# A change to a kernel

A Trainium2 kernel in raw Bass. Each change is traced through the code before it is run; then its result is given, and at the end why.

## The inputs

From the reference program:

~~~python
D_MODEL = 2048
BATCH = 1
SEQ = 256
DEPTH = 1
N_META = 16
CONV_CH = D_MODEL
CONV_WIDTH = 31
GLA_HEADS = 4
GLA_DK = D_MODEL // 2 // GLA_HEADS
GLA_DV = D_MODEL // GLA_HEADS
GLA_GATE_RANK = 16
GLA_TAU = 16.0
GLA_CHUNK = 64
PEER_HEADS = 8
PEER_NKEYS = 128
PEER_N = PEER_NKEYS * PEER_NKEYS
PEER_DK = 256
PEER_TOPK = 16
PEER_TOKEN_BLOCK = 128
EPS = 1e-6
COL_CONV = 2 * CONV_CH
COL_Q = GLA_HEADS * GLA_DK
COL_K = GLA_HEADS * GLA_DK
COL_V = GLA_HEADS * GLA_DV
COL_R = GLA_HEADS * GLA_DV
COL_A = GLA_GATE_RANK
COL_MERGE = 2 * D_MODEL
COL_TOTAL = COL_CONV + COL_Q + COL_K + COL_V + COL_R + COL_A + COL_MERGE
N_MEM = 256
N_MIXERS = 2
EXPAND = 2
INNER = EXPAND * D_MODEL
XA_HEADS = 4
XA_WIDTH = INNER // 4
XA_DIM = XA_WIDTH // XA_HEADS
MIX_WIDTH = INNER - XA_WIDTH
DN_HEAD_DIM = 128
DN_V_HEADS = MIX_WIDTH // DN_HEAD_DIM
DN_QK_HEADS = DN_V_HEADS // 2
DN_QK_WIDTH = DN_QK_HEADS * DN_HEAD_DIM
DN_CONV = 4
DN_CHUNK = 64
SB_HEAD_DIM = 128
SB_BLOCK = 128
def setup_inputs(seed=0):
    out = dict(first_inputs(seed))
    for name, value in second_inputs(seed + 1).items():
        if name != "x":
            out[name + "_2"] = value
    return out
def setup_inputs(seed=0):
    import zlib
    import numpy as np
    out = dict(_drawn_inputs(seed))
    spreads = {}
    factors = {'conv_ln_g': 2.966,
     'conv_ln_b': 3.087,
     'gla_norm_g': 3.449,
     'norm_g_2': 3.802,
     'mem_norm_g_2': 8.0,
     'xa_q_norm_g_2': 8.0,
     'xa_k_norm_g_2': 8.0,
     'dn_out_norm_g_2': 6.136}
    for name, (base, spread) in spreads.items():
        noise = np.random.default_rng([zlib.crc32(name.encode()), seed]).standard_normal(out[name].shape)
        drawn = base * np.exp(spread * noise) if base else spread * noise
        out[name] = __import__('jax').numpy.asarray(drawn.astype(out[name].dtype))
    for name, factor in factors.items():
        out[name] = (out[name] * factor).astype(out[name].dtype)
    return out
~~~

## The kernel

This version passes the check below. Parts that the changes do not touch are left out, as marked.

~~~python
import itertools
import math
from contextlib import ExitStack, contextmanager
import concourse.bass as bass
from concourse import mybir
F32 = mybir.dt.float32
U32 = mybir.dt.uint32
ALU = mybir.AluOpType
ACT = mybir.ActivationFunctionType
AX = mybir.AxisListType
ds = bass.ds
P = 128
D = 2048
# ... lines 14 to 17 left out
MT = TX // P
# ... lines 19 to 38 left out
PH, NKEY, PTOP = 8, 128, 16
CD = 1280
DH = 128
# ... lines 42 to 61 left out
def build(nc, a, out):
# ... lines 63 to 82 left out
    with outer:
# ... lines 84 to 89 left out
        iota = tensor("iota", [P, NKEY])
# ... lines 91 to 93 left out
        keyi = tensor("keyi", [P, 2, PTOP], U32)
        posi = tensor("posi", [P, 3, PTOP], U32)
        idx = tensor("idx", [P, MT * PH, PTOP], U32)
# ... lines 97 to 106 left out
        def load_panels(sp, source, turns, g0, first=1):
            if turns > first:
                with sp.Fori(first, turns) as i:
# ... lines 110 to 126 left out
        first = [x for j in range(KT) for x in (("a", j), ("b", j))]
        first += [("k", t) for t in range(NT)] + [("q", t) for t in range(NT)]
        first += [("v", t) for t in range(KT)] + [("r", t) for t in range(KT)]
        first += [x for t in range(KT) for x in (("m", t), ("y", t))]
        first += [x for t in range(KT) for x in (("g", t), ("o", t))]
        NF = len(first)
# ... lines 133 to 167 left out
        with phase() as c:
# ... lines 169 to 181 left out
            with nc.Block() as block:
# ... lines 183 to 202 left out
                def _(pool):
# ... lines 204 to 206 left out
                    nc.gpsimd.affine_select(out=ident[:, :], in_=ones[:, :], compare_op=ALU.is_equal, fill=0.0,
                                            base=0, pattern=[[-1, P]], channel_multiplier=1).then_inc(id_done, 1)
                    nc.gpsimd.iota(iota[:, :], [[1, NKEY]], base=0, channel_multiplier=0,
# ... lines 210 to 232 left out
                def _(pe):
                    at = [0]
                    def bank_free(n):
                        kind, t = first[n]
# ... lines 237 to 256 left out
                    def stream(upto):
                        for n in range(at[0], upto):
                            kind, t = first[n]
# ... lines 260 to 425 left out
                def _(act):
                    at = [2 * KT]
                    def evict_to(upto):
                        for n in range(at[0], upto):
                            kind, t = first[n]
# ... lines 431 to 452 left out
                    def fade(x, src, by):
                        nc.scalar.activation(x, src, ACT.Exp, scale=1.0 / GTAU).then_inc(by, 1)
# ... lines 455 to 461 left out
                    def o_norm(n):
# ... lines 463 to 468 left out
                        nc.scalar.activation(rsn[:, 0, :], ssn, ACT.Sqrt, bias=eps_c[:, :], scale=1.0 / GDV).then_inc(o_roots, 1)
                    def o_evict(n):
                        act.wait_ge(o_inv, n + 1)
                        for h in range(GH):
                            nc.scalar.activation(o_tok[:, h, :], PS[:, h, :], ACT.Copy, scale=rsn[:, 1, h:h + 1]).then_inc(o_out, 1)
# ... lines 474 to 480 left out
                    for m, rows in enumerate((P, P, NM)):
                        nc.scalar.activation(ss[0:rows, 1, m:m + 1], ss[0:rows, 0, m:m + 1], ACT.Sqrt,
                                             bias=eps_c[0:rows, :], scale=1.0 / D).then_inc(rt_done, 1)
                    act.wait_ge(par_in, 16)
                    for k in range(1, KT, 2):
                        act.wait_ge(tr, k + 1)
                        nc.scalar.activation(xT[:, k, :], PS[:, norm_bank(k), 0:T], ACT.Copy,
                                             scale=pcol("norm1_g", k)).then_inc(ev_act, 1)
# ... lines 489 to 495 left out
                    for half in range(2):
                        evict_to(34 + 2 * half)
                        tb, col, _ = PAR["b_alpha"]
                        for t in range(4 * half, 4 * half + 4):
                            act.wait_ge(z_ready, t + 1)
                            nc.scalar.activation(bT[:, t, :], PS[:, t % 4, 0:T], ACT.Identity,
                                                 bias=par[:, tb, col + t:col + t + 1]).then_inc(z_out, 1)
                    act.wait_ge(z_out, NT)
                    nc.scalar.activation(ls, bT, ACT.Abs).then_inc(lg, 1)
                    act.wait_ge(lg, 1)
                    nc.scalar.activation(ls, ls, ACT.Exp, scale=-1.0).then_inc(lg, 1)
                    act.wait_ge(lg, 2)
                    nc.scalar.activation(ls, ls, ACT.Ln, bias=1.0).then_inc(lg, 1)
# ... lines 509 to 522 left out
                    nc.scalar.activation(rstd, PS[:, 1, 0:TX], ACT.Sqrt, bias=eps_c[:, :], scale=1.0 / D).then_inc(root, 1)
                    evict_to(54)
                    act.wait_ge(normed, 1)
                    for k in range(KT):
                        nc.scalar.activation(conv_y[:, k, :], conv_y[:, k, :], ACT.Silu, bias=pcol("conv_ln_b", k),
                                             scale=pcol("conv_ln_g", k)).then_inc(conv_act, 1)
# ... lines 529 to 555 left out
                def _(dve):
                    at = [0]
                    def evict_to(upto):
                        for n in range(at[0], upto):
                            kind, t = first[n]
# ... lines 561 to 642 left out
                    nc.vector.tensor_tensor_reduce(out=S[:, 0:4, :].rearrange("p t n -> p (t n)"), in0=xtok[:, 1, :], in1=xtok[:, 1, :],
                                                   scale=1.0, scalar=0.0, op0=ALU.mult, op1=ALU.add,
# ... lines 645 to 663 left out
                    done = 0
                    tb, col, _ = PAR["conv_b"]
                    for g in range(KT // 2):
                        dve.wait_ge(glu, 2 * g + 2)
                        for tap in range(CONV_W):
                            for j in (2 * g, 2 * g + 1):
# ... lines 670 to 674 left out
                                else:
                                    dve.wait_ge(taps_done, done - 1)
# ... lines 677 to 679 left out
                                done += 1
# ... lines 681 to 737 left out
        HN, US, GS, VS, OS = MT * PH, 4, 4, 4, 4
        CG = D - CD
        h_tok = spot(0, MT, D)
        xn_tok = spot(4096, MT, D)
        xnT = spot(8192, KT, TX)
        W0 = ring[:, :, :, :].rearrange("p s k n -> p (s k n)").rearrange("p (i t) -> p i t", t=P)
        W1 = spot(4096, NKEY, P)
        weights_of = (W0, W1)
        Ug = spot(12544, US, D)
        mem_tok, kraw, grow = spot(16640, MT, D), spot(20736, 2 * PH, P), spot(33536, D)
        keyT, memT = spot(31488, 2 * PH, P), spot(27392, KT, TX)
        scores = (spot(33536, PH, 2 * NKEY), spot(25344, PH, 2 * NKEY))
        q2T = spot(22272, 2, 2, TX)
        first, second = spot(22272, OS, NKEY), spot(22272 + OS * NKEY, OS, NKEY)
        Vg = spot(23296, GS, CG)
        Vd = spot(23296 + GS * CG, VS, CD)
        assert 23296 + GS * CG + VS * CD <= 31488
        kx, vx = spot(31488, XH * XD // P, TX), spot(33536, MT, XH * XD)
        frow, junk, y_tok, xn2 = spot(4096, D), spot(8192, D), spot(12544, MT, D), spot(16640, MT, D)
        hT, x1 = xnT, h_tok
        _o = [20736]
        def piece(*shape):
            _o[0] += math.prod(shape)
            return spot(_o[0] - math.prod(shape), *shape)
        keys, wall, turned = piece(MT, 2, P), piece(MT, P), piece(3, P)
        ex, den, rden = piece(HN, PTOP), piece(HN), piece(HN)
        dots, gel, negmax = piece(2, PTOP), piece(PTOP), piece(HN)
        assert _o[0] <= 22272
        _o[0] = 23296
        sw2, cand, cand2 = piece(2, NKEY), piece(PTOP * PTOP), piece(PTOP * PTOP)
        val, idxf, posf, best = piece(2, PTOP), piece(2, PTOP), piece(2, PTOP), piece(HN, PTOP)
        hot, ssp, ssm = piece(2, PTOP, PTOP), piece(MT, 8), piece(2, MT)
        rs2, ssf = piece(2, MT), piece(6, MT)
        assert _o[0] <= 25344
        LOWEST = -3.0e38
        LINKS = 20
        WS = 5
        wts = ring[:, :, :, :].rearrange("p s k n -> p (s k n)")[:, 0:WS * KT * P].rearrange("p (s k n) -> p s k n", k=KT, n=P)
        wt_in = [sem(f"wt_in{s}") for s in range(WS)]
        ab_in = sem("wab_in")
# ... lines 778 to 795 stand in the diff
            vg_in = [sem(f"vg_in{s}") for s in range(GS)]
            vd_in = [sem(f"vd_in{s}") for s in range(VS)]
            with nc.Block() as block:
                @block.sync
                def _(sp):
                    for m in range(MT):
                        sp.dma_start(mem_tok[:, m, :], a["mem_2"][0, m * P:(m + 1) * P, :]).then_inc(m_in, 16)
                    load_panels(sp, wout_panel, 2, G_WO)
                    load_panels(sp, wq_panel, 2, G_WQ, 0)
                    load_turn(sp, kvk_panel, 0, G_KK)
                    load_turn(sp, kvv_panel, 0, G_KV)
                    sp.wait_ge(found, HN)
                    sp.wait_ge(tile_ready, KV_END)
                    for i in range(NKEY):
                        if i >= VS:
                            sp.wait_ge(vd_used, i - VS + 1)
                        sp.dma_start(Vd[:, i % VS, :], a["peer_vd"][i * P:(i + 1) * P, :]).then_inc(vd_in[i % VS], 16)
                        if i == 80:
                            sp.wait_ge(vd_used, 32)
                            sp.dma_start(frow, a["normf_g"].unsqueeze(0).broadcast_to([P, D])).then_inc(f_in, 16)
                            sp.dma_start(wab, a["dn_ab"]).then_inc(ab_in, 16)
                    for s in range(WS):
                        sp.wait_ge(vd_used, min(16 * (s + 1), NKEY - 1))
                        sp.dma_start(wts[:, s, :, :], a["dn_tiles"][48 + s]).then_inc(wt_in[s], 16)
                @block.gpsimd
                def _(pool):
                    for m in range(MT):
                        nc.gpsimd.dma_start(h_tok[:, m, :], a["x"][0, m * P:(m + 1) * P, :]).then_inc(x_in, 16)
                    for n, name in enumerate(("peer_k1", "peer_k2")):
                        nc.gpsimd.dma_start(kraw[:, n * PH:(n + 1) * PH, :],
                                            a[name][0].rearrange("h n d -> n h d")).then_inc(k_in, 16)
                    nc.gpsimd.dma_start(grow, a["norm2_g"][0:1, :].broadcast_to([P, D])).then_inc(g_in, 16)
                    for n in range(HN):
                        pool.wait_ge(found, n + 1)
                        for j in range(PTOP):
                            at = n * PTOP + j
                            if at >= US:
                                pool.wait_ge(u_used, at - US + 1)
                                pool.sem_inc(pool_step, 1)
# ... lines 835 to 844 stand in the diff
                            nc.gpsimd.indirect_dma_start(
                                Vg[:, at % GS, :], None, a["peer_vg"],
                                bass.IndirectOffsetOnAxis(ap=idx[:, n, j:j + 1], axis=0)).then_inc(vg_in[at % GS], 16)
                    pool.wait_ge(x_in, 32)
                    pool.wait_ge(k_in, 32)
                    pool.wait_ge(g_in, 16)
                @block.tensor
                def _(pe):
                    def h_transposes(p):
                        pe.wait_ge(h_added, 2 * p + 2)
                        if p == 0:
                            pe.wait_ge(kt_out, 1)
                        elif p >= 2:
                            pe.wait_ge(ht_out, 2 * p - 2)
                        for k in range(2):
                            for m in range(MT):
                                last = nc.tensor.transpose(PS[:, 4 + p % 2, k * TX + m * P:k * TX + (m + 1) * P],
                                                           h_tok[:, m, p * PW + k * P:p * PW + (k + 1) * P], ident[:, :])
                        last.then_inc(ht_done, 1)
                    def mem_transposes(n):
                        pe.wait_ge(m_scaled, MT)
                        if n == 0:
                            pe.wait_ge(kt_out, 1)
                        elif n >= 2:
                            pe.wait_ge(mt_out, 2 * n - 2)
                        for k in range(2):
                            for m in range(MT):
                                last = nc.tensor.transpose(PS[:, 6 + n % 2, k * TX + m * P:k * TX + (m + 1) * P],
                                                           mem_tok[:, m, (2 * n + k) * P:(2 * n + k + 1) * P], ident[:, :])
                        last.then_inc(mt_done, 1)
                    for p in range(2 * RING):
                        s = p % RING
                        pe.wait_ge(slot_loaded[s], 16 * (G_WO // RING + 1 + p // RING))
                        for m in range(MT):
                            n = MT * p + m
                            if n >= 4:
                                pe.wait_ge(h_added, n - 3)
# ... lines 882 to 885 left out
                        if p == 0:
                            pe.wait_ge(k_in, 32)
                            for n in range(2 * PH):
# ... lines 889 to 896 left out
                    def score_products(h):
# ... lines 898 to 903 left out
                        for m in range(MT):
                            for side in range(2):
                                last = nc.tensor.matmul(PS[:, 4 + h % 2, (2 * m + side) * NKEY:(2 * m + side + 1) * NKEY],
                                                        q2T[:, h % 2, side, m * P:(m + 1) * P], keyT[:, side * PH + h, :],
                                                        start=True, stop=True)
                        last.then_inc(sc_done, 1)
                    for h in range(PH):
# ... lines 911 to 929 left out
                    score_products(PH - 1)
                    pe.wait_ge(mt_out, KT)
                    for s in range(RING):
                        pe.wait_ge(slot_loaded[s], 16 * (G_KK // RING + 1))
                        for h in range(TPP):
                            t = s * TPP + h
                            if t < 4:
                                pe.wait_ge(q_out, 2 * PH - 3 + t)
                            else:
                                pe.wait_ge(kk_taken, t - 3)
# ... lines 940 to 943 left out
                    for s in range(RING):
                        pe.wait_ge(slot_loaded[s], 16 * (G_KV // RING + 1))
                        for m in range(MT):
                            t = s * MT + m
                            if t < 4:
                                pe.wait_ge(kk_taken, TPI - 3 + t)
                            else:
                                pe.wait_ge(kv_taken, t - 3)
                            for k in range(KT):
                                last = nc.tensor.matmul(PS[:, t % 4, 0:PW], memT[:, k, m * P:(m + 1) * P], ring[:, s, k, :],
                                                        start=(k == 0), stop=(k == KT - 1))
                            last.then_inc(tile_ready, 1)
                    def pick_transposes(m):
                        pe.wait_ge(found, PH * (m + 1))
                        if m == 0:
                            pe.wait_ge(sc_out, 2 * PH)
                        else:
                            pe.wait_ge(it_out, m)
                        for side in range(2):
                            nc.tensor.transpose(PS[:, 5, side * P:(side + 1) * P], keys[:, m, side, :], ident[:, :])
                        pe.wait_ge(w_ready, PH * (m + 1))
                        nc.tensor.transpose(PS[:, 5, 2 * P:3 * P], wall[:, m, :], ident[:, :]).then_inc(it_done, 1)
                    def dense(i, m):
                        pe.wait_ge(vd_in[i % VS], 16 * (i // VS + 1))
                        if i == 0:
                            pe.wait_ge(w_out, NKEY // 4 * (m + 1))
                            if m == 0:
                                pe.wait_ge(kv_taken, TPI)
                                pe.wait_ge(sc_out, 2 * PH)
                        for at in range(0, CD, BANK):
                            w = min(BANK, CD - at)
                            to = PS[:, 2 * m + at // BANK, :] if w == BANK else PS[:, 4 + m, 0:w]
                            last = nc.tensor.matmul(to, weights_of[m][:, i, :], Vd[:, i % VS, at:at + w],
                                                    start=(i == 0), stop=(i == NKEY - 1))
                        return last
                    for m in range(MT):
                        pick_transposes(m)
                        for t in range(P):
# ... lines 982 to 988 stand in the diff
                            if m and t % 32 == 31:
                                dense(t // 32, 0)
                    for i in range(NKEY):
                        if i >= VS:
                            dense(i, 0)
                        last = dense(i, 1)
                        if i < NKEY - 1:
                            last.then_inc(vd_used, 1)
                        else:
                            last.then_inc(y_dense, 1)
                    for m in range(MT):
                        pe.wait_ge(xn2_ready, m + 1)
                        if m == 0:
                            pe.wait_ge(y_added, 2 * MT)
                        for k in range(KT):
                            last = nc.tensor.transpose(PS[:, k // 2, (k % 2) * TX + m * P:(k % 2) * TX + (m + 1) * P],
                                                       xn2[:, m, k * P:(k + 1) * P], ident[:, :])
                            if m and k % 2:
                                last.then_inc(nt_done, 1)
                @block.scalar
                def _(act):
                    def h_evict(p):
                        act.wait_ge(ht_done, p + 1)
                        for k in range(2):
                            nc.scalar.activation(xnT[:, 2 * p + k, :], PS[:, 4 + p % 2, k * TX:(k + 1) * TX], ACT.Copy,
                                                 scale=pcol("norm2_g", 2 * p + k)).then_inc(ht_out, 1)
                    def h_square(p):
                        for m in range(MT):
                            act.wait_ge(h_added, 2 * p + m + 1)
                            nc.scalar.activation(xn_tok[:, m, p * PW:(p + 1) * PW], h_tok[:, m, p * PW:(p + 1) * PW], ACT.Square,
                                                 accum_out=ssp[:, m, p:p + 1]).then_inc(h_squares, 1)
                    def mem_evict(n):
                        act.wait_ge(mt_done, n + 1)
                        for k in range(2):
                            nc.scalar.activation(memT[:, 2 * n + k, :], PS[:, 6 + n % 2, k * TX:(k + 1) * TX], ACT.Copy,
                                                 scale=pcol("mem_norm_g_2", 2 * n + k)).then_inc(mt_out, 1)
                    for p in range(2 * RING):
                        if p == 1:
# ... lines 1027 to 1033 left out
                            nc.scalar.activation(ssm[:, 1, :], ssm[:, 0, :], ACT.Sqrt, bias=eps_c[:, :], scale=1.0 / D).then_inc(m_roots, 1)
                        if p == 2:
                            act.wait_ge(m_scale, 1)
                            for m in range(MT):
                                nc.scalar.activation(mem_tok[:, m, :], mem_tok[:, m, :], ACT.Copy,
                                                     scale=ssm[:, 0, m:m + 1]).then_inc(m_scaled, 1)
                        if p:
                            h_evict(p - 1)
                            if p >= 4:
                                mem_evict(2 * (p - 4))
                                mem_evict(2 * (p - 4) + 1)
                        if p < 2 * RING - 1:
                            h_square(p)
                    h_evict(2 * RING - 1)
                    h_square(2 * RING - 1)
                    act.wait_ge(h_sum, 1)
                    nc.scalar.activation(rs2[:, 1, :], rs2[:, 0, :], ACT.Sqrt, bias=eps_c[:, :], scale=1.0 / D).then_inc(h_roots, 1)
                    def score_evict(h):
                        act.wait_ge(sc_done, h + 1)
                        if h == 0:
                            act.wait_ge(h_scale, 1)
                            act.wait_ge(xn_done, MT)
                        for m in range(MT):
                            nc.scalar.activation(scores[m][:, h, :], PS[:, 4 + h % 2, m * 2 * NKEY:(m + 1) * 2 * NKEY], ACT.Copy,
                                                 scale=rs2[:, 0, m:m + 1]).then_inc(sc_out, 1)
                    def gates(n):
                        act.wait_ge(max_ready, n + 1)
                        nc.scalar.activation(ex[:, n, :], best[:, n, :], ACT.Exp, bias=negmax[:, n:n + 1],
                                             accum_out=den[:, n:n + 1]).then_inc(exp_ready, 1)
                    def gelu(n):
                        act.wait_ge(u_used, PTOP * (n + 1))
                        if n:
                            act.wait_ge(w_ready, n)
                        nc.scalar.activation(gel, dots[:, n % 2, :], ACT.Gelu).then_inc(gelu_ready, 1)
                    def w_evict(g):
                        m, t = divmod(4 * g, P)
                        act.wait_ge(oh_used, 4 * g + 4)
                        nc.scalar.activation(weights_of[m][:, :, t:t + 4].rearrange("p i t -> p t i"),
                                             PS[:, 6 + g % 2, :].rearrange("p (t i) -> p t i", i=NKEY), ACT.Copy).then_inc(w_out, 1)
# ... lines 1073 to 1080 stand in the diff
                            if h >= 2:
                                act.wait_ge(sc_done, h - 1)
                            nc.scalar.activation(q2T[:, h % 2, side, :], PS[:, (2 * h + side) % 4, 0:TX], ACT.Copy).then_inc(q_out, 1)
                            if h and side == 0:
                                score_evict(h - 1)
                        if h in (4, 6):
                            gates(h // 2 - 2)
# ... lines 1088 to 1096 stand in the diff
                                nc.scalar.activation(kx[:, t, :], PS[:, t % 4, 0:TX], ACT.Copy).then_inc(kk_taken, 1)
                        if n in (4, 5):
                            for t in range(4 * (n - 4), 4 * (n - 3)):
                                act.wait_ge(tile_ready, TPI + TPP * G_KV + t + 1)
# ... lines 1101 to 1115 stand in the diff
                    for m in range(MT):
                        act.wait_ge(y_added, 2 * m + 2)
                        if m:
                            act.wait_ge(f_squares, 2)
                        total(0, h_tok, m)
                        act.wait_ge(f_squares, 2 * m + 1)
                        nc.scalar.activation(ssf[:, 2, m:m + 1], ssf[:, 0, m:m + 1], ACT.Sqrt, bias=eps_c[:, :], scale=1.0 / D).then_inc(f_roots, 1)
                        act.wait_ge(y_ready, m + 1)
                        total(1, y_tok, m)
                        act.wait_ge(f_chain, 3 * m + 2)
                        nc.scalar.activation(ssf[:, 4, m:m + 1], ssf[:, 1, m:m + 1], ACT.Sqrt, bias=eps_c[:, :], scale=1.0 / D).then_inc(f_roots, 1)
                    for k in range(1, KT, 4):
                        act.wait_ge(nt_done, k // 2 + 1)
                        for j in (k - 1, k):
                            nc.scalar.activation(hT[:, j, :], PS[:, j // 2, (j % 2) * TX:(j % 2 + 1) * TX], ACT.Copy,
                                                 scale=pcol("norm_g_2", j)).then_inc(nt_out, 1)
                @block.vector
                def _(dve):
                    dve.wait_ge(x_in, 32)
                    for p in range(2 * RING):
                        if p == 2:
                            dve.wait_ge(m_roots, 1)
                            nc.vector.reciprocal(ssm[:, 0, :], ssm[:, 1, :]).then_inc(m_scale, 1)
                        for m in range(MT):
                            dve.wait_ge(tile_ready, TPI + TPP * G_WO + MT * p + m + 1)
                            hc = h_tok[:, m, p * PW:(p + 1) * PW]
                            nc.vector.tensor_tensor(hc, hc, PS[:, (MT * p + m) % 4, 0:PW], ALU.add).then_inc(h_added, 1)
                    dve.wait_ge(h_squares, 4 * RING)
                    nc.vector.tensor_reduce(rs2[:, 0, :], ssp, axis=AX.X, op=ALU.add).then_inc(h_sum, 1)
                    dve.wait_ge(h_roots, 1)
                    nc.vector.reciprocal(rs2[:, 0, :], rs2[:, 1, :]).then_inc(h_scale, 1)
                    dve.wait_ge(h_scale, 1)
                    dve.wait_ge(g_in, 16)
                    for m in range(MT):
                        nc.vector.scalar_tensor_tensor(xn_tok[:, m, :], h_tok[:, m, :], rs2[:, 0, m:m + 1], grow,
                                                       ALU.mult, ALU.mult).then_inc(xn_done, 1)
                    def search(n):
                        m, h = divmod(n, PH)
# ... lines 1154 to 1177 left out
                            yield from top16(val[:, side, :], keyi[:, side, :], src[:, side, :], sw2[:, side, :])
                        dve.wait_ge(chain, at[0])
                        then(nc.vector.tensor_copy(idxf, keyi[:, :, :]))
                        then(nc.vector.tensor_tensor(cand.rearrange("p (a b) -> p a b", b=PTOP),
                                                     val[:, 0, :].unsqueeze(2).broadcast_to([P, PTOP, PTOP]),
                                                     val[:, 1, :].unsqueeze(1).broadcast_to([P, PTOP, PTOP]), ALU.add))
                        yield
                        dve.wait_ge(chain, at[0])
                        yield from top16(best[:, n, :], posi[:, 0, :], cand, cand2)
                        dve.wait_ge(chain, at[0])
                        nc.vector.tensor_scalar(negmax[:, n:n + 1], best[:, n, 0:1], -1.0, None, ALU.mult).then_inc(max_ready, 1)
                        then(nc.vector.tensor_scalar(posi[:, 1, :], posi[:, 0, :], 4, None, ALU.logical_shift_right))
                        then(nc.vector.tensor_scalar(posi[:, 2, :], posi[:, 0, :], PTOP - 1, None, ALU.bitwise_and))
                        yield
                        dve.wait_ge(chain, at[0])
                        then(nc.vector.tensor_copy(posf, posi[:, 1:3, :]))
                        dve.wait_ge(chain, at[0])
                        then(nc.vector.tensor_tensor(hot, posf.unsqueeze(3).broadcast_to([P, 2, PTOP, PTOP]),
                                                     iota[:, 0:PTOP].unsqueeze(1).unsqueeze(1).broadcast_to([P, 2, PTOP, PTOP]),
                                                     ALU.is_equal))
                        yield
                        dve.wait_ge(chain, at[0])
                        then(nc.vector.tensor_tensor(hot, hot, idxf.unsqueeze(2).broadcast_to([P, 2, PTOP, PTOP]), ALU.mult))
                        yield
                        dve.wait_ge(chain, at[0])
                        picked = keys[:, m, :, h * PTOP:(h + 1) * PTOP]
                        then(nc.vector.tensor_reduce(picked, hot, axis=AX.X, op=ALU.add))
                        yield
                        dve.wait_ge(chain, at[0])
                        nc.vector.scalar_tensor_tensor(idx[:, n, :], picked[:, 0, :], float(NKEY), picked[:, 1, :],
                                                       ALU.mult, ALU.add).then_inc(found, 1)
                        assert at[0] == LINKS * (n + 1), at
                    def weights(n):
                        m, h = divmod(n, PH)
                        dve.wait_ge(exp_ready, n + 1)
                        nc.vector.reciprocal(rden[:, n:n + 1], den[:, n:n + 1]).then_inc(den_ready, 1)
                        dve.wait_ge(den_ready, n + 1)
# ... lines 1215 to 1229 stand in the diff
                    for n in range(HN):
                        runs = beside.get(n, ())
                        steps = itertools.chain.from_iterable(search(later) for later in runs)
                        for j in range(PTOP):
                            at = n * PTOP + j
                            dve.wait_ge(u_in[at % US], 16 * (at // US + 1))
                            nc.vector.tensor_tensor_reduce(out=Ug[:, at % US, :], in0=Ug[:, at % US, :],
                                                           in1=xn_tok[:, n // PH, :], scale=1.0, scalar=0.0, op0=ALU.mult,
                                                           op1=ALU.add, accum_out=dots[:, n % 2, j:j + 1]).then_inc(u_used, 1)
                            if j == 2 and n:
# ... lines 1240 to 1253 stand in the diff
                            at = n * PTOP + j
                            hc = h_tok[:, m, CD:D]
                            dve.wait_ge(vg_in[at % GS], 16 * (at // GS + 1))
                            if at:
                                dve.wait_ge(vg_used, at)
                            nc.vector.scalar_tensor_tensor(hc, Vg[:, at % GS, :], wall[:, m, h * PTOP + j:h * PTOP + j + 1], hc,
                                                           ALU.mult, ALU.add).then_inc(vg_used, 1)
                    dve.wait_ge(y_dense, 1)
                    dve.wait_ge(f_in, 16)
                    def add_dense(m):
                        hc = h_tok[:, m, 0:2 * BANK]
                        nc.vector.tensor_tensor(hc, hc, PS[:, 2 * m:2 * m + 2, :].rearrange("p b n -> p (b n)"),
                                                ALU.add).then_inc(y_added, 1)
                        hc, w = h_tok[:, m, 2 * BANK:CD], CD - 2 * BANK
                        nc.vector.tensor_tensor(hc, hc, PS[:, 4 + m, 0:w], ALU.add).then_inc(y_added, 1)
                        dve.wait_ge(y_added, 2 * m + 2)
                    def scaled(m):
                        nc.vector.tensor_tensor(y_tok[:, m, :], h_tok[:, m, :], frow, ALU.mult).then_inc(y_ready, 1)
                    def row_sums(m):
                        dve.wait_ge(f_roots, 2 * m + 1)
                        nc.vector.reciprocal(ssf[:, 3, m:m + 1], ssf[:, 2, m:m + 1]).then_inc(f_chain, 1)
                        dve.wait_ge(f_chain, 3 * m + 1)
                        dve.wait_ge(f_squares, 2 * m + 2)
                        nc.vector.scalar_tensor_tensor(ssf[:, 1, m:m + 1], ssf[:, 1, m:m + 1], ssf[:, 3, m:m + 1], ssf[:, 3, m:m + 1],
                                                       ALU.mult, ALU.mult).then_inc(f_chain, 1)
                    def second_norm(m):
                        dve.wait_ge(f_roots, 2 * m + 2)
                        nc.vector.reciprocal(ssf[:, 5, m:m + 1], ssf[:, 4, m:m + 1]).then_inc(f_chain, 1)
                        dve.wait_ge(f_chain, 3 * m + 3)
                        nc.vector.tensor_scalar(xn2[:, m, :], y_tok[:, m, :], ssf[:, 3, m:m + 1], ssf[:, 5, m:m + 1], ALU.mult,
                                                ALU.mult).then_inc(xn2_ready, 1)
                    add_dense(0)
                    scaled(0)
                    add_dense(1)
                    row_sums(0)
                    scaled(1)
# ... lines 1290 to 1334 left out
        before = [{kind: sum(1 for x in tiles[:n] if x[0] == kind) for kind in "xcz"} for n in range(NTILE + 1)]
# ... lines 1336 to 1339 left out
        for i in range(NG):
# ... lines 1341 to 1346 left out
            at = done = 0
            for name, n in inner:
                at += n
                upto = total * at // weight
                plan += [(f"g{i}{name}", upto - done)]
                done = upto
# ... lines 1353 to 1382 left out
        SC, XS = DH ** -0.5, XD ** -0.5
# ... lines 1384 to 1395 left out
        with phase() as c:
# ... lines 1397 to 1410 left out
            with nc.Block() as block:
# ... lines 1412 to 1691 left out
                def _(act):
# ... lines 1693 to 1713 left out
                    def norm_roots(n):
                        _, per, scale, _ = norm_jobs[n]
# ... lines 1716 to 1719 left out
                        nc.scalar.activation(rtj[:, 0:w, :], PS[:, 0:w // 2, :].rearrange("p b (t n) -> p (b t) n", n=TX),
                                             ACT.Sqrt, bias=eps_c[:, :], scale=scale).then_inc(roots, 1)
# ... lines 1722 to 1728 left out
                    def out_roots(i):
# ... lines 1730 to 1732 left out
                        nc.scalar.activation(rto[:, :, :], PS[:, 4:6, :].rearrange("p b (t n) -> p (b t) n", n=TX), ACT.Sqrt,
                                             bias=eps_c[:, :], scale=1.0 / DH).then_inc(o_roots, 1)
# ... lines 1735 to 1741 left out
                    nc.scalar.activation(abT[:, 0, :], abT[:, 0, :], ACT.Identity, bias=hlog[:, 1:2]).then_inc(bchain, 1)
                    act.wait_ge(bchain, 1)
                    nc.scalar.activation(tmpa, abT[:, 0, :], ACT.Abs).then_inc(bchain, 1)
                    act.wait_ge(bchain, 2)
                    nc.scalar.activation(tmpa, tmpa, ACT.Exp, scale=-1.0).then_inc(bchain, 1)
                    act.wait_ge(bchain, 3)
                    nc.scalar.activation(tmpa, tmpa, ACT.Ln, bias=1.0).then_inc(bchain, 1)
# ... lines 1749 to 1760 left out
                    for h in range(XH):
                        for m in range(MT):
                            n = MT * h + m
                            act.wait_ge(mx, 2 * MT * (h + 1))
                            nc.scalar.activation(xs[:, n, :], PS[:, 4, m * TX:(m + 1) * TX], ACT.Exp,
                                                 bias=red[:, 1, n:n + 1], scale=XS, accum_out=red[:, 2, n:n + 1]).then_inc(e_done, 1)
# ... lines 1767 to 2033 left out
    for at, w in ((C_MERGE, w_co), (C_MERGE + D, w_go)):
# ... lines 2035 to 2039 left out
    for name, (t, at, rows) in PAR.items():
# ... lines 2041 to 2057 left out
~~~

## The check

Each version is built for the chip and then run in the instruction-level simulator with its race detector on. The run must end, and the outputs must be finite and agree with the reference within bounds. A version can fail by a data race, a semaphore race, a deadlock, NaN or inf, wrong values, a read of memory that it has not written, or a refusal by the build. The simulator fills memory that was never written with NaN and refuses most reads of bytes that still belong to an earlier tile.

## Change 1, to the kernel above

~~~diff
--- before.py
+++ after.py
@@ -778,18 +778,24 @@
         wab = spot(4096 + 3328, KT, 2 * VH)
         beside = {0: (2, 3), 1: (4, 5), 2: (6, 7)}
         beside.update({n: (n + 5,) for n in range(3, HN - 5)})
-        FIRST_HOT = 12
+        FIRST_HOT = PH + 1
+        STEPS = (HN - FIRST_HOT) * PTOP
+        def hot_tokens(at):
+            s = at - FIRST_HOT * PTOP
+            return range(s * P // STEPS, (s + 1) * P // STEPS) if s >= 0 else range(0)
         with phase() as c:
             (x_in, g_in, k_in, m_in, f_in, kt_tr, kt_out, h_added, h_squares, ht_done, ht_out, m_squares, m_roots,
              m_scale, m_scaled, mt_done, mt_out, h_sum, h_roots, h_scale, xn_done, q_out, sc_done, sc_out, chain, max_ready,
-             exp_ready, found, den_ready, u_used, gelu_ready, w_ready, kk_taken, kv_taken, it_done, it_out, oh_ready, oh_used, w_done,
+             exp_ready, found, den_ready, u_used, gelu_ready, w_ready, kk_taken, kv_taken, it_done, it_out, hot_pool, hot_abs, hot_act,
+             hot_dve, oh_used, w_done,
              w_out, vd_used, vg_used, y_dense, y_added, f_squares, f_roots, f_scale, y_ready, f_chain, xn2_ready, nt_done,
              nt_out, pool_step, dve_step, pe_step) = (sem("p_" + n) for n in (
                 "x_in", "norm2_in", "keys_in", "mem_in", "normf_in", "keys_transposed", "keys_out", "h_added", "h_squares",
                 "h_transposed", "h_transposed_out", "mem_squares", "mem_roots", "mem_scale", "mem_scaled", "mem_transposed", "mem_out", "h_sum",
                 "h_roots", "h_scale", "xn_done", "q_out", "scores_done", "scores_out", "search_chain", "max_ready", "exp_ready",
                 "found", "den_ready", "u_used", "gelu_ready", "weights_ready", "kk_taken", "kv_taken", "picks_transposed",
-                "picks_out", "onehot_ready", "onehot_used", "scatter_done", "scatter_out", "vd_used", "vg_used", "y_dense",
+                "picks_out", "onehot_pool", "onehot_distance", "onehot_act", "onehot_dve", "onehot_used", "scatter_done",
+                "scatter_out", "vd_used", "vg_used", "y_dense",
                 "y_added", "f_squares", "f_roots", "f_scale", "y_ready", "f_chain", "xn2_ready", "xn2_transposed", "hT_out", "pool_step",
                 "dve_step", "pe_step"))
             u_in = [sem(f"u_in{s}") for s in range(US)]
@@ -835,10 +841,22 @@
                             nc.gpsimd.indirect_dma_start(
                                 Ug[:, at % US, :], None, a["peer_u"][0],
                                 bass.IndirectOffsetOnAxis(ap=idx[:, n, j:j + 1], axis=0)).then_inc(u_in[at % US], 16)
+                            for t in hot_tokens(at):
+                                pool.wait_ge(it_out, 1)
+                                if t >= OS:
+                                    pool.wait_ge(oh_used, t - OS + 1)
+                                nc.gpsimd.tensor_scalar(first[:, t % OS, :], iota[:, :], turned[:, 0, t:t + 1],
+                                                        turned[:, 2, t:t + 1], ALU.is_equal, ALU.mult).then_inc(hot_pool, 1)
                     pool.wait_ge(exp_ready, HN)
                     for n in range(HN):
                         for j in range(PTOP):
                             at = n * PTOP + j
+                            if at == GS:
+                                for t in range(P, MT * P):
+                                    pool.wait_ge(it_out, MT)
+                                    pool.wait_ge(oh_used, t - OS + 1)
+                                    nc.gpsimd.tensor_scalar(second[:, t % OS, :], iota[:, :], turned[:, 1, t - P:t - P + 1],
+                                                            None, ALU.is_equal).then_inc(hot_pool, 1)
                             if at >= GS:
                                 pool.wait_ge(vg_used, at - GS + 1)
                                 pool.sem_inc(pool_step, 1)
@@ -982,7 +1000,11 @@
                             n = m * P + t
                             if t % 4 == 0 and n >= 8:
                                 pe.wait_ge(w_out, n // 4 - 1)
-                            pe.wait_ge(oh_ready, n + 1)
+                            pe.wait_ge(hot_pool, n + 1)
+                            if m == 0:
+                                pe.wait_ge(hot_act, n + 1)
+                            else:
+                                pe.wait_ge(hot_dve, t + 1)
                             last = nc.tensor.matmul(PS[:, 6 + (n // 4) % 2, (t % 4) * P:(t % 4 + 1) * P], second[:, n % OS, :],
                                                     first[:, n % OS, :], start=True, stop=True)
                             last.then_inc(oh_used, 1)
@@ -1073,8 +1095,18 @@
                     def picks_evict(m):
                         act.wait_ge(it_done, m + 1)
                         if m:
-                            act.wait_ge(oh_ready, P * m)
+                            act.wait_ge(hot_pool, P)
+                            act.wait_ge(hot_act, P)
                         nc.scalar.activation(turned, PS[:, 5, 0:3 * P].rearrange("p (a n) -> p a n", n=P), ACT.Copy).then_inc(it_out, 1)
+                    def second_hot(t):
+                        act.wait_ge(it_out, 1)
+                        if t >= OS:
+                            act.wait_ge(oh_used, t - OS + 1)
+                        nc.scalar.activation(second[:, t % OS, :], iota[:, :], ACT.Abs, bias=turned[:, 1, t:t + 1],
+                                             scale=-1.0).then_inc(hot_abs, 1)
+                        act.wait_ge(hot_abs, t + 1)
+                        nc.scalar.activation(second[:, t % OS, :], second[:, t % OS, :], ACT.Relu, bias=1.0,
+                                             scale=-1.0).then_inc(hot_act, 1)
                     for h in range(PH):
                         for side in range(2):
                             act.wait_ge(tile_ready, TPI + TPP * G_WQ + 2 * h + side + 1)
@@ -1088,9 +1120,6 @@
                     score_evict(PH - 1)
                     done = 2
                     for n in range(HN):
-                        for later in beside.get(n, ()):
-                            gates(later)
-                            done += 1
                         if n in (2, 3):
                             for t in range(4 * (n - 2), 4 * (n - 1)):
                                 act.wait_ge(tile_ready, TPI + TPP * G_KK + t + 1)
@@ -1101,15 +1130,20 @@
                                 act.wait_ge(found, PH)
                                 nc.scalar.activation(vx[:, t % MT, (t // MT) * PW:(t // MT + 1) * PW], PS[:, t % 4, 0:PW],
                                                      ACT.Copy).then_inc(kv_taken, 1)
-                        if n == FIRST_HOT - 2:
+                        if n == PH:
                             picks_evict(0)
-                        if n >= FIRST_HOT:
-                            for g in range(8 * (n - FIRST_HOT), 8 * (n - FIRST_HOT) + 8):
-                                w_evict(g)
+                        for j in range(PTOP):
+                            for t in hot_tokens(n * PTOP + j):
+                                second_hot(t)
+                                if t % 4 == 3 and t > 3:
+                                    w_evict(t // 4 - 1)
+                        for later in beside.get(n, ()):
+                            gates(later)
+                            done += 1
                         gelu(n)
                     assert done == HN
                     picks_evict(1)
-                    for g in range(P // 4, MT * P // 4):
+                    for g in range(P // 4 - 1, MT * P // 4):
                         w_evict(g)
                     def total(n, src, m):
                         nc.scalar.activation(junk, src[:, m, :], ACT.Square, accum_out=ssf[:, n, m:m + 1]).then_inc(f_squares, 1)
@@ -1215,15 +1249,13 @@
                         dve.wait_ge(gelu_ready, n + 1)
                         nc.vector.scalar_tensor_tensor(wall[:, m, h * PTOP:(h + 1) * PTOP], gel, rden[:, n:n + 1], ex[:, n, :],
                                                        ALU.mult, ALU.mult).then_inc(w_ready, 1)
-                    def one_hots(n):
+                    def first_hot(n):
                         m, t = divmod(n, P)
                         if t == 0:
                             dve.wait_ge(it_out, m + 1)
-                        if n >= OS:
-                            dve.wait_ge(oh_used, n - OS + 1)
-                        nc.vector.tensor_scalar(second[:, n % OS, :], iota[:, :], turned[:, 1, t:t + 1], None, ALU.is_equal)
+                        dve.wait_ge(oh_used, n - OS + 1)
                         nc.vector.tensor_scalar(first[:, n % OS, :], iota[:, :], turned[:, 0, t:t + 1], turned[:, 2, t:t + 1],
-                                                ALU.is_equal, ALU.mult).then_inc(oh_ready, 1)
+                                                ALU.is_equal, ALU.mult).then_inc(hot_dve, 1)
                     for n in range(2):
                         for _ in search(n):
                             pass
@@ -1240,14 +1272,11 @@
                                 weights(n - 1)
                             for _ in range(len(runs) + (j % 4 == 3)):
                                 next(steps, None)
-                            if n >= FIRST_HOT:
-                                for t in range(2):
-                                    one_hots(2 * (at - FIRST_HOT * PTOP) + t)
                         for _ in steps:
                             pass
                     weights(HN - 1)
                     for n in range(P, MT * P):
-                        one_hots(n)
+                        first_hot(n)
                     for n in range(HN):
                         m, h = divmod(n, PH)
                         for j in range(PTOP):
~~~

### Trace

1. Hunks in order.
- Setup: `FIRST_HOT` 12 to 9, `STEPS = 7*16 = 112`, `hot_tokens(at)`; `oh_ready` replaced by `hot_pool`, `hot_abs`, `hot_act`, `hot_dve`.
- Pool, U loop: writes `first[:, t % OS]` from `turned` rows 0 and 2.
- Pool, V loop: at `at == GS`, writes `second` for tokens 128..255 from `turned` row 1.
- PE: waits on `hot_pool` plus `hot_act` (m=0) or `hot_dve` (m=1).
- Act: `picks_evict` waits; new `second_hot`; gates moved later in the trip; `picks_evict(0)` at n=8; `w_evict` interleaved; tail starts at g=31.
- DVE: `first_hot` only for tokens 128..255; the hot calls in the dots loop are removed.

2. Names. The tuple unpacks 13+13+13+3+12+4 = 58 semaphores. The strings count 9+9+9+8+7+4+10+2 = 58, and the order agrees around the new ones (`picks_out`, `onehot_pool`, `onehot_distance`, `onehot_act`, `onehot_dve`, `onehot_used`). No printed line still names `oh_ready`. Net growth is three semaphores; the total held across phases is not printed.

3. Token coverage. at=144: s=0, range(0,1). at=150: s=6, range(6,8). at=159: s=15, 1920//112=17 to 2048//112=18, so token 17. at=255: s=111, 14208//112=126 to 128, tokens 126 and 127. Consecutive ranges share endpoints, so all 128 tokens occur once, in order. Below 144 the range is empty. Pool and Act use the same function.

4. Values. Abs gives |-iota + turned1|; Relu gives relu(1 - that). Indices are integers in fp32, so the result is 1 on equality and 0 elsewhere, as `is_equal` gives. The in-place Relu reads the Abs output on one engine; is it ordered? `act.wait_ge(hot_abs, t + 1)` stands between them. `bias=1.0` is a float form the kernel already passes for Ln. The Trainium skill's ScalarE page says relu and abs are in every table set, so no missing function arises.

5. Operands on Pool: `iota`, `turned` and `first` are SBUF, so its ban on PSUM is not touched. Scalars are fp32 [P,1]. Each core reads only its own partitions of data written by Act, so the skill's warning about cross-core Pool reads does not apply. On whether Pool accepts `tensor_scalar` with `is_equal` then `mult`, the Trainium skill does not say; that remains a residual risk.

6. Slots 0..3, first use. `first` is 22272..22784 and `second` 22784..23296, over `q2T` and part of `kraw`. Could PE still read `q2T`? Both writers wait `it_out >= 1`, from `picks_evict(0)` after `it_done >= 1`, which PE raises after all score products. PE matmuls complete in program order, so those reads are over, and so are the `kraw` transposes.

7. Slot reuse, t=4: both writers wait `oh_used >= 1`, so token 0's matmul is complete. Middle, t=64: `oh_used >= 61`, token 60. PE at token n waits `hot_pool >= n+1` and `hot_act >= n+1`, each with a single in-order source. At n=128 writers swap: Pool writes `second[0]` after `oh_used >= 125`, and token 124's matmul had waited for Act's write of that slot. DVE's `first[0]` waits 125 likewise, after Pool's write. The swap is ordered through PE. Last: token 255 waits `oh_used >= 252`.

8. `turned` overwrite. `picks_evict(1)` writes it while Pool may still read m=0 columns? `act.wait_ge(hot_pool, P)` needs all 128 Pool ops; `hot_act >= 128` covers Act's own Abs reads, since each Relu waits for its Abs. New readers take `it_out >= 2`: Pool by `wait_ge(it_out, MT)`, DVE at t=0. That closes both directions.

9. PSUM banks 6 and 7. t=7 runs `w_evict(0)`, t=11 `w_evict(1)`, t=127 `w_evict(30)`; the tail runs 31..63, so each group once. PE at n=8 waits `w_out >= 1` before rewriting bank 6; n=12 waits 2; n=128 waits 31, available before the tail; n=132 waits 32, from `w_evict(31)`. While Act reads bank 6, PE is confined to bank 7. Group 31 has m=0 by divmod(124,128), so it goes to W0.

10. W0 lies on `ring` and is now written sooner. Are panels still being read? `w_evict` waits `oh_used`, and PE issues hot matmuls after every panel product. W1 covers `xn_tok` and most of `Ug`; `w_evict(32)` follows `gelu(15)`, which waits `u_used >= 256`. The dots are finished.

11. Deadlock at the start. Act at n=8 waits `it_done`; PE needs `w_ready >= 8`, that is `weights(7)` at DVE n=8, j=2, which needs `gelu(7)`, issued by Act in the previous trip, and exps from `gates(7)` at n=2. `found >= 8` comes from the searches beside n=0..2. PE's kk and kv products need Act's evictions at n=2..5. All precede n=8. DVE needs U rows to at=130, and Pool's first hot wait comes only after DMA 144 is issued.

12. Deadlock within n=9. Act runs tokens 0..17 after `gelu(8)` (`u_used >= 144`, available). Pool issues U DMA `at` before its tokens, then waits `oh_used`. Token 12 on Pool needs `oh_used >= 9`, so token 8, so `w_out >= 1`, which Act raises after `second_hot(7)`, needing `oh_used >= 4`. Every edge goes to a smaller token. DVE in trip n needs only `gelu(n-1)` and earlier exps, never Act's trip n tokens, so `u_used` keeps moving. `gates(14)` now follows the tokens; its `max_ready` comes from DVE, and `weights(14)` comes only in DVE trip 15. At at=255 Pool waits `oh_used >= 124`, reached from Act's trip 15 before `gelu(15)`. The early gates wait on searches that DVE advances without waiting on that trip's Act. The search's opening lines are left out; in the printed part its waits are on `chain`.

13. Deadlock in the V phase. Pool passes `exp_ready >= 16`, issues four Vg DMAs, then builds 128 one-hots before waiting `vg_used`. DVE makes its 128 `first` rows before any Vg use. Neither needs the other except through PE. Inside m=1 PE's `dense(0, 0)` waits `w_out >= 32`, given by `w_evict(31)`, right after `picks_evict(1)`; `dense(0..3)` needs four Vd slots, loaded without waiting `vd_used`. No cycle.

14. Early Vg writes at 23296..26368 cover `hot`, `val`, `best` and part of `scores[1]`. `found >= 16` was waited by Pool in the U loop and `exp_ready >= 16` covers `best` after the gates move. The removed DVE hot calls took their `oh_used` waits away, but in that loop DVE now touches neither one-hot buffer; `wall` and `keys` writes for m=1 are disjoint from the m=0 transposes.

15. Forecast: no fault was found. The riskiest new access is Pool's read of `turned` against its rewrite, closed by `act.wait_ge(hot_pool, P)`; next is the writer swap at token 128, closed by `oh_used >= 125`. Remaining doubt is the builder's acceptance of the Pool comparison and the semaphore total. The version is expected to pass.

Verdict before the run: it passes the check (chance of passing: 84 in 100).

### Result

The version passed the check. It also gave the right result on a Trainium2 chip.

## Why change 1 passed

A near version deadlocked:

~~~text
DeadlockException: Deadlock detected!
simulate(): machine quiescent with 22 timeline(s) still parked — deadlock:
  core 0 I-12109: parked on SemWait { wait: SyncWait { sync_type: semaphore, id: 136, ant_name: Some("p_max_ready"), wait_mode: sem_ge_imm, wait_value: Some(15), wait_reg: None }, receive_overhead_ns: 8 }
  core 0 I-14108: parked on SemWait { wait: SyncWait { sync_type: semaphore, id: 170, ant_name: Some("u_in1"), wait_mode: sem_ge_imm, wait_value: Some(608), wait_reg: None }, receive_overhead_ns: 7 }
[cut]
~~~

From that version to this one:

~~~diff
--- before.py
+++ after.py
@@ -1121,7 +1121,4 @@
                     done = 2
                     for n in range(HN):
-                        for later in beside.get(n, ()):
-                            gates(later)
-                            done += 1
                         if n in (2, 3):
                             for t in range(4 * (n - 2), 4 * (n - 1)):
@@ -1141,4 +1138,7 @@
                                 if t % 4 == 3 and t > 3:
                                     w_evict(t // 4 - 1)
+                        for later in beside.get(n, ()):
+                            gates(later)
+                            done += 1
                         gelu(n)
                     assert done == HN
~~~

The riskiest place is Act's order in trip 9, where one-hot tokens begin while search 14 still runs. Here the tokens come first, and `gates(later)` stands after them.

The near version put `gates(14)` ahead of them. Its message shows `p_max_ready` awaiting 15, which is `gates(14)`, and `u_in1` awaiting 608 = 16*(37+1), which is DVE's dot at `at` = 149.

The rest of the ring is likely, since the message is cut. At `at` = 148 Pool must build token 4 and waits `oh_used` >= 1. PE's matmul for token 0 waits `hot_act` >= 1. Act's `second_hot(0)` was queued behind `gates(14)`. U row 149 is therefore never issued, DVE cannot finish search 14 in trip 9, and `max_ready` stays at 14.

In this version Act builds tokens 0 to 17 first. Pool can then issue rows up to 159, DVE finishes search 14, and `gates(14)` passes before `gelu(9)`.

The deciding rule comes from the code: each engine's queued waits run in program order, so a wait must not stand ahead of work its own satisfaction needs. The message confirms the two ends.

The slot, bank and `turned` handovers are closed by the `oh_used`, `w_out` and `hot_pool` waits.

The trace in hindsight. The forecast was right, and step 12 decided it by finding that `gates(14)` "now follows the tokens".

One sentence there is false: "DVE in trip n needs only `gelu(n-1)` and earlier exps, never Act's trip n tokens". DVE's dot 149 needs Pool to pass token 4, hence `oh_used` >= 1, hence `hot_act` >= 1 from Act's trip 9. With that edge missing, the trace noted the new position of the gates without showing what it prevents.

The other steps' counts and waits hold when recounted. Steps 2 and 5 left the semaphore total and Pool's two-operation comparison open. The simulator pass settles both for the build, and the chip's right result settles the comparison there. Step 12 also rested on left-out opening lines of `search`.

To carry over. When one-hot work is split over Pool, Act and PE and Pool also feeds DVE's loads, follow each DVE load wait through Pool's interleaved waits back to Act, and check that Act issues the needed work before any wait on DVE's result from that same trip.
